# A change to a kernel

A Trainium2 kernel in Tile. Each change is traced through the code before it is run; then its result is given, and at the end why.

## The inputs

From the reference program:

~~~python
D_MODEL = 1024
BATCH = 1
SEQ = 512
DEPTH = 2
CHUNK = 64
N_META = 16
Q_BLOCK = 128
N_A = max(1, DEPTH // 2)
N_B = DEPTH - N_A
N_HEADS = 8
A_HEAD_DIM = D_MODEL // N_HEADS
A_KV_HEADS = 2
IDX_HEADS = 8
IDX_DIM = 64
TOPK_MAX = 256
A_Q = N_HEADS * A_HEAD_DIM
A_KV = A_KV_HEADS * A_HEAD_DIM
A_IDXQ = IDX_HEADS * IDX_DIM
A_SPLITS = [A_Q, A_Q + A_KV, A_Q + 2 * A_KV, A_Q + 2 * A_KV + A_IDXQ,
            A_Q + 2 * A_KV + A_IDXQ + IDX_DIM]
A_IN = A_Q + 2 * A_KV + A_IDXQ + IDX_DIM + IDX_HEADS
B_HEAD_DIM = D_MODEL // (2 * N_HEADS)
B_V_DIM = 2 * B_HEAD_DIM
B_Q = 2 * N_HEADS * B_HEAD_DIM
B_KV = 2 * N_HEADS * B_HEAD_DIM + N_HEADS * B_V_DIM
REL_BUCKETS = 32
REL_MAX_DIST = 128
D_FF = 2816
CONV_W = 3
EPS = 1e-6
NEG_INF = -1e30
FAR_CHUNK = 1 << 30
kernel_name = "yoco_dsa_diffattn_convffn_trunk"
_drawn_inputs = setup_inputs
def setup_inputs(seed: int = 0) -> dict:
    key = jax.random.key(seed)
    ks = jax.random.split(key, 26)
    f32 = jnp.float32
    def nrm(k, shape, scale):
        return jax.random.normal(k, shape, f32) * scale
    def gain(k, shape):
        return 1.0 + 0.05 * jax.random.normal(k, shape, f32)
    return {
        "x": nrm(ks[0], (BATCH, SEQ, D_MODEL), 1.0),
        "meta_tokens": nrm(ks[1], (N_META, D_MODEL), 1.0),
        "rel_table": nrm(ks[2], (REL_BUCKETS, N_HEADS), 0.5),
        "ln_attn_g": gain(ks[3], (DEPTH, D_MODEL)),
        "ln_ffn_g": gain(ks[4], (DEPTH, D_MODEL)),
        "w_in_a": nrm(ks[5], (N_A, D_MODEL, A_IN), D_MODEL ** -0.5),
        "w_o_a": nrm(ks[6], (N_A, A_Q, D_MODEL), A_Q ** -0.5),
        "qn_a": gain(ks[7], (N_A, A_HEAD_DIM)),
        "kn_a": gain(ks[8], (N_A, A_HEAD_DIM)),
        "kv_norm_g": gain(ks[9], (D_MODEL,)),
        "w_kv_b": nrm(ks[10], (D_MODEL, B_KV), D_MODEL ** -0.5),
        "kn_b": gain(ks[11], (B_HEAD_DIM,)),
        "w_q_b": nrm(ks[12], (N_B, D_MODEL, B_Q), D_MODEL ** -0.5),
        "qn_b": gain(ks[13], (N_B, B_HEAD_DIM)),
        "lam_q1": nrm(ks[14], (N_B, B_HEAD_DIM), 0.1),
        "lam_k1": nrm(ks[15], (N_B, B_HEAD_DIM), 0.1),
        "lam_q2": nrm(ks[16], (N_B, B_HEAD_DIM), 0.1),
        "lam_k2": nrm(ks[17], (N_B, B_HEAD_DIM), 0.1),
        "subln_b": gain(ks[18], (N_B, B_V_DIM)),
        "w_o_b": nrm(ks[19], (N_B, N_HEADS * B_V_DIM, D_MODEL), (N_HEADS * B_V_DIM) ** -0.5),
        "w_up": nrm(ks[20], (DEPTH, D_MODEL, 2 * D_FF), D_MODEL ** -0.5),
        "conv_w": nrm(ks[21], (DEPTH, CONV_W, 2 * D_FF), CONV_W ** -0.5),
        "conv_b": nrm(ks[22], (DEPTH, 2 * D_FF), 0.01),
        "w_down": nrm(ks[23], (DEPTH, D_FF, D_MODEL), D_FF ** -0.5),
    }
def setup_inputs(seed=0):
    import zlib
    import numpy as np
    out = dict(_drawn_inputs(seed))
    spreads = {}
    factors = {'qn_a': 4.619,
     'kn_a': 4.793,
     'lam_q1': 200.0,
     'conv_b': 4.514,
     'kn_b': 3.111,
     'qn_b': 3.179,
     'subln_b': 2.944}
    for name, (base, spread) in spreads.items():
        noise = np.random.default_rng([zlib.crc32(name.encode()), seed]).standard_normal(out[name].shape)
        drawn = base * np.exp(spread * noise) if base else spread * noise
        out[name] = __import__('jax').numpy.asarray(drawn.astype(out[name].dtype))
    for name, factor in factors.items():
        out[name] = (out[name] * factor).astype(out[name].dtype)
    return out
~~~

## The kernel

This version passes the check below. Parts that the changes do not touch are left out, as marked.

~~~python
import heapq
import math
import concourse.bass as bass
import concourse.tile as tile
from concourse import mybir
from concourse._compat import with_exitstack
from concourse.masks import make_identity
F32 = mybir.dt.float32
F32R = mybir.dt.float32r
AF = mybir.ActivationFunctionType
OP = mybir.AluOpType
PSUM = bass.MemoryType.PSUM
# ... lines 13 to 15 left out
T = 528
NM = 16
NB = 4
HN = (272, 256)
# ... lines 20 to 27 left out
C_G = 0
# ... lines 29 to 45 left out
    def tile(self, shape, dt, tag, name, bufs=None):
        return self.p.tile(shape, dt, tag=tag, name=name, bufs=self.b[tag])
class Weights:
    RAW = 3
    RING = {"w": 3, "s": 2}
    def __init__(self, nc, pool, par):
        self.nc, self.pool, self.par = nc, pool, par
        self.units, self.loads, self.raw, self.out = [], [], {}, {}
        self.loaded = self.scaled = self.ready = self.taken = self.freed = 0
        self.held = {"w": 0, "s": 0}
        self.sums, self.summed = {}, 0
        self.extra = None
    def add(self, src, n=8, m=128, g=None, lo="v", fold=None):
        self.units.append(("c", (len(self.loads),), n, m, lo))
        self.loads.append((src, n, m, g, fold))
    def add_pair(self, a, b):
        r = (len(self.loads), len(self.loads) + 1)
        for kind in ("G", "S12", "S34", "A22"):
            self.units.append((kind, r, 8, 128, "p" if kind == "A22" else "v"))
        for src in (a, b):
            self.loads.append((src, 8, 128, None, None))
    def load(self):
        src, n, m, g, fold = self.loads[self.loaded]
        raw = self.pool.tile([128, 8, 128], F32, tag="raw", name="raw", bufs=self.RAW)
        dst = raw[:, :n, :m]
        self.nc.sync.dma_start(dst if fold is None else dst.rearrange("p (a k) c -> p a k c", a=fold), src)
        self.raw[self.loaded] = raw
        self.loaded += 1
    def scale(self):
        src, n, m, g, fold = self.loads[self.scaled]
        if g is not None:
# ... lines 77 to 81 left out
    def add_up(self):
        kind, rs = self.units[self.summed][:2]
        if self.ring(kind) == "s":
            g, v = (self.raw[r] for r in rs)
            t = self.extra.tile([128, 8, 128], F32, tag="S", name="S", bufs=2)
            add = self.nc.gpsimd.tensor_tensor
            if kind == "S12":
                add(t[:, 0:4], v[:, 0:4], v[:, 4:8], op=OP.add)
                add(t[:, 4:8], t[:, 0:4], g[:, 0:4], op=OP.subtract)
                self.s2 = t[:, 4:8]
            else:
                add(t[:, 0:4], g[:, 0:4], v[:, 0:4], op=OP.subtract)
                add(t[:, 4:8], g[:, 4:8], self.s2, op=OP.subtract)
            self.sums[self.summed] = t
        self.summed += 1
    def can_add_up(self):
# ... lines 98 to 100 left out
        if self.ring(kind) == "s":
            return self.extra is not None and rs[-1] < self.scaled and len(self.sums) < 2
        return True
    def split(self):
        nc = self.nc
        kind, rs, n, m, lo = self.units[self.ready]
        ring = self.ring(kind)
        pool, tag = (self.pool, "") if ring == "w" else (self.extra, "s")
        if ring == "s":
            r = self.sums.pop(self.ready)
# ... lines 111 to 115 left out
        hi = pool.tile([128, 8, 128], F32R, tag=tag + "hi", name="hi", bufs=self.RING[ring])
        lt = pool.tile([128, 8, 128], F32R, tag=tag + "lo", name="lo", bufs=self.RING[ring])
        nc.scalar.copy(hi[:, :n, :m], r)
        eng = nc.vector if lo == "v" else nc.gpsimd
        eng.tensor_tensor(lt[:, :n, :m], r, hi[:, :n, :m].bitcast(F32), op=OP.subtract)
# ... lines 121 to 123 left out
        self.out[self.ready] = (hi, lt)
        self.held[ring] += 1
        self.ready += 1
    def can_split(self):
# ... lines 128 to 131 left out
        if ring == "s" and self.extra is None:
# ... lines 133 to 160 left out
class Trunk:
# ... lines 162 to 167 left out
    def pool(self, name, bufs=1, space=None):
        kw = {} if space is None else {"space": space}
        return self.tc.tile_pool(name=name, bufs=bufs, **kw)
    def pe(self, us):
        self.clock += us
        if self.bg is not None:
# ... lines 174 to 177 left out
    def poll(self):
        while self.later and self.later[0][0] <= self.clock:
            heapq.heappop(self.later)[2]()
        while self.bg is not None and self.credit > 0:
# ... lines 182 to 190 left out
    def fill(self, us):
        end = self.clock + us
        while self.filler is not None and self.clock < end:
            try:
                if next(self.filler) is False:
# ... lines 196 to 201 left out
    def drain(self):
        while self.filler is not None:
            c = self.clock
            self.fill(1e6)
            assert self.filler is None or self.clock > c, "filler is blocked"
    def run(self, gen):
        for _ in gen:
            self.poll()
    def mm(self, out, w, x, k, s, kw=0, kx=0, m=128, start=0, first=False, last=False):
        c0 = start if s == 0 else 0
# ... lines 212 to 215 left out
        for p, (wi, xi) in enumerate(((0, 0), (0, 1), (1, 0))):
# ... lines 217 to 219 left out
    def lin(self, x, evac, n=8, m=128, start=0, halves=(0, 1), w=None, kw=0, kx=0, done=True, tag="sp"):
        if w is None:
# ... lines 222 to 230 left out
    def halves(self, name):
        return tuple(self.ps.tile([128, 512], F32, tag="one", name=name) for _ in range(2))
# ... lines 233 to 237 left out
    def setup(self):
# ... lines 239 to 255 left out
        for s in (1, 0):
            c = slice(HO[s], HO[s] + HN[s])
# ... lines 258 to 283 left out
    def plan_weights(self):
        a, add = self.a, self.wt.add
        add(a["w_in"][16][:, :, 0:72], m=72)
        for j in range(4):
            add(a["w_in"][12 + j], lo="v" if j < 2 else "p")
        for j in range(8, 12):
            add(a["w_in"][j], lo="p")
        for j in range(8):
            add(a["w_in"][j], lo="p")
        wo = a["w_o_a"].rearrange("(a m) p k c -> a p m k c", m=2)
        for g in range(2):
            for j in range(4):
                add(wo[j][:, :, 4 * g:4 * g + 4, :], lo="p" if g == 0 else "v", fold=2)
        self.plan_ffn(0)
        for p in range(4):
            for src, j, g in self.project_order(p):
                add(a[src][j], g=C_G + 8 * g)
        for m in range(KC):
            add(a["w_o_b"][m][:, 0:6, :], n=6)
        wo = a["w_o_b"].rearrange("(a m) p k c -> a p m k c", m=4)
        for j in range(2):
            add(wo[j][:, :, 6:8, :], fold=4)
        self.plan_ffn(1)
    def project_order(self, p):
        return [("w_kv", p, 2), ("w_kv", 4 + p, 2), ("w_q", p, 3), ("w_q", 4 + p, 3),
                ("w_kv", 8 + 2 * p, 2), ("w_kv", 9 + 2 * p, 2)]
    PARTS = ((0, 6), (6, 12), (12, 17), (17, 22))
    PLAIN = 2
    def plan_ffn(self, l):
        wu, wd = self.a["w_up"][l], self.a["w_down"][l]
        for f in range(NF):
            if f < self.PLAIN:
                for e in range(2):
                    self.wt.add(wu[f + NF * e])
            else:
                self.wt.add_pair(wu[f], wu[f + NF])
            for f0, f1 in self.PARTS:
                if f == (f1 if f1 < NF else NF - 1):
                    for m in range(KC):
                        self.wt.add(wd[m][:, f0:f1, :], n=f1 - f0)
    def table(self, func, after=None):
        src = self.warm[:, 0:1] if after is None else after
        self.nc.scalar.activation(self.warm[:src.shape[0], 1:2], src, func, scale=0.0)
    def lam(self, tmp):
        nc, par = self.nc, self.par
        lam = tmp.tile([128, 4], F32, name="lam")
        junk = tmp.tile([128, 64], F32, name="junk")
        for s in range(2):
            c = C_LAM + 128 * s
            nc.vector.tensor_tensor_reduce(out=junk, in0=par[:, c:c + 64], in1=par[:, c + 64:c + 128],
                                           scale=1.0, scalar=0.0, op0=OP.mult, op1=OP.add,
                                           accum_out=lam[:, s:s + 1])
        nc.scalar.activation(lam[:, 0:2], lam[:, 0:2], AF.Exp)
        nc.vector.tensor_sub(lam[:, 2:3], lam[:, 1:2], lam[:, 0:1])
        nc.vector.tensor_scalar(self.nlam, lam[:, 2:3], 1.0, -LAM_INIT, op0=OP.mult, op1=OP.add)
    HALF_REL = ((0, 512), (512, NREL))
    def bias_table(self, ps, tmp):
        nc = self.nc
        b = ps.tile([128, 1024], F32, tag="sp", name="btab")
        for (c0, c1), oh in zip(self.HALF_REL, self.oh):
            row = tmp.tile([8, T], F32, tag="q", name="brow", bufs=16)
            n = c1 - c0
            nc.tensor.matmul(b[:8, c0:c0 + n], self.tab, oh[:, :n], start=True, stop=True)
            nc.vector.tensor_scalar(row[:, :n], b[:8, c0:c0 + n], -1.0, None, op0=OP.mult)
            nc.gpsimd.dma_start(self.nbias[:, :, c0:c1], row[:, None, :n].to_broadcast([8, 128, n]))
        self.pe(2.2)
        big = tmp.tile([64, 64], F32, name="big")
        nc.gpsimd.memset(big, BIG)
        nc.gpsimd.dma_start(
            bass.AP(tensor=self.nbias.tensor, offset=self.nbias.offset + 127 + 464,
                    ap=[[NREL - 1, 64], [128 * NREL, 8], [1, 64]]), big[:, None, :].to_broadcast([64, 8, 64]))
        nc.gpsimd.dma_start(
            self.mbias, bass.AP(tensor=self.nbias.tensor, offset=self.nbias.offset + 127 + 400,
                                ap=[[NREL - 1, 16], [128 * NREL, 8], [1, 16]]))
    def bias(self, pool, i, h, bufs):
        if i < 0:
            return self.mbias[:, h, :]
        k = n_keys(i)
        t = pool.tile([128, T], F32, tag="nb", name="nb", bufs=bufs)
        self.nc.sync.dma_start(
            t[:, :k], bass.AP(tensor=self.nbias.tensor,
                              offset=self.nbias.offset + h * 128 * NREL + 127 + 528 - k,
                              ap=[[NREL - 1, 128], [1, k]]))
        return t[:, :k]
    def xtile(self, s):
        n = HN[s] + 8 * s
        full = tuple(self.X.tile([128, 8, n], F32R, tag=f"x{w}{s}", name=f"x{w}{s}") for w in "hl")
        return tuple(t[:, :, 8 * s:] for t in full) + full
    def add_h(self, m, ps, s, start=0, whole=False):
        c0 = start if s == 0 else HO[1]
        c1 = T if s == 1 or whole else HN[0]
        self.nc.vector.tensor_tensor(self.h[m][:, c0:c1], ps[:, 240 + c0:240 + c1], self.h[m][:, c0:c1], op=OP.add)
    def norm_sum(self, tmp, s, m, start=0):
        nc = self.nc
        c0, n = (start, HN[s] - start) if s == 0 else (HO[s], HN[s])
        acc = self.acc[s][:, :n]
        if m == 0:
            nc.scalar.activation(acc, self.h[m][:, c0:c0 + n], AF.Square)
        else:
# ... lines 383 to 389 stand in the diff
        w = n // nt
        def stats():
            st = ps.tile([128, 512], F32, tag="one", name="st")
            for c in range(nt):
                nc.tensor.matmul(st[:w, 2 * c:2 * c + 2], self.acc[s][:, c * w:(c + 1) * w], self.ones,
                                 start=True, stop=True)
            r = tmp.tile([128, 16], F32, tag="nr", name="nr", bufs=2)
            nc.scalar.activation(r[:w, 0:2 * nt], st[:w, 0:2 * nt], AF.Sqrt, bias=self.eps[:w], scale=1.0 / D)
            nc.vector.reciprocal(r[:w, 8:8 + 2 * nt], r[:w, 0:2 * nt])
            self.pe(0.214 * nt)
            self.defer(0.5 * gap, lambda: apply(r))
        def apply(r):
            R = ps.tile([128, 512], F32, tag="one", name="R")
            for c in range(nt):
                nc.tensor.transpose(R[:, c * w:(c + 1) * w], r[:w, 8 + 2 * c:9 + 2 * c].to_broadcast([w, 128]),
                                    self.ident[:w, :w])
            self.pe(0.107 * nt)
            dst[s] = self.xtile(s)
            xh, xl = dst[s][:2]
            o = c0 - HO[s]
            for m in range(KC):
                xf = tmp.tile([128, T], F32, tag=self.xx[0], name="nxf", bufs=self.xx[1])
                hm = self.h[m][:, c0:c0 + n]
                if g is None:
                    nc.vector.tensor_tensor(xf[:, :n], hm, R[:, :n], op=OP.mult)
# ... lines 415 to 422 stand in the diff
        st = self.ps.tile([128, 512], F32, tag="one", name="stk")
        rhs = self.ones if groups == 1 else self.ind
        for c in range(6):
            self.nc.tensor.matmul(st[:88, 2 * c:2 * c + 2], sq[:, 88 * c:88 * (c + 1)], rhs, start=True, stop=True)
        self.pe(6 * 0.214)
        return st
    def query_stats(self, sq, rhs, blocks=range(-1, NB)):
        st = self.ps.tile([128, 512], F32, tag="one", name="stq")
        for b in blocks:
            c0, n = q_cols(b)
            c = 2 * b if b >= 0 else 8
            self.nc.tensor.matmul(st[:n, c:c + 2], sq[:, c0:c0 + n], rhs, start=True, stop=True)
        self.pe(len(blocks) * 0.214)
        return st
    def replicate(self, tmp, r, groups):
        nc = self.nc
        R = self.ps.tile([128, 1024], F32, tag="sp", name="Rk")
        if groups > 1:
            w = 128 // groups
            ex = tmp.tile([128, 6, 128], F32, tag="ex", name="ex")
            nc.gpsimd.tensor_scalar(ex[:88].rearrange("p c (g w) -> p c g w", g=groups),
                                    r[:88, :, :, None].to_broadcast([88, 6, groups, w]), 1.0, 1.0,
                                    op0=OP.mult, op1=OP.mult)
        for c in range(6):
            src = r[:88, c, 0:1].to_broadcast([88, 128]) if groups == 1 else ex[:88, c, :]
            nc.tensor.transpose(R[:, 248 + 88 * c:336 + 88 * c], src, self.ident[:88, :88])
        self.pe(6 * 0.107)
        return R[:, 248:776]
    def values(self, vp, vf, tag, dst, bufs=1):
        nc = self.nc
        vt = self.ps.tile([128, 1024], F32, tag="sp", name="vt")
        for c in range(5):
            k0, n = key_chunk(c)
            nc.tensor.transpose(vt[:n, c * 128:(c + 1) * 128], vf[:, k0:k0 + n], self.ident)
        self.pe(5 * 0.107)
        vh = vp.tile([128, 5, 128], F32R, tag=tag + "h", name="vh", bufs=bufs)
        vl = vp.tile([128, 5, 128], F32R, tag=tag + "l", name="vl", bufs=bufs)
        for n, c0, c1 in ((128, 0, 4), (16, 4, 5)):
            v = vt[:n, 128 * c0:128 * c1].rearrange("p (c d) -> p c d", d=128)
            nc.scalar.copy(vh[:n, c0:c1], v)
            nc.vector.tensor_tensor(vl[:n, c0:c1], v, vh[:n, c0:c1].bitcast(F32), op=OP.subtract)
        dst.append((vh, vl))
    def mixer_a(self):
        nc, par = self.nc, self.par
        self.xx, self.tm = ("xx", 8), ("tm", 3)
        with self.pool("ap") as ap:
            A = {"ap": ap, "ps": self.ps, "x": [None, None]}
            self.start_a(A)
            self.index_a(A)
            self.attend_a(A)
    def start_a(self, A):
        nc, ap, ps, x = self.nc, A["ap"], A["ps"], A["x"]
        wt = self.wt
        self.tab = ap.tile([32, 8], F32, name="tab")
        nc.scalar.dma_start(self.tab, self.a["table"])
        self.oh = []
        for c0, c1 in self.HALF_REL:
            self.oh.append(ap.tile([32, T], F32, tag="q", name="oh", bufs=16))
            nc.scalar.dma_start(self.oh[-1][:, :c1 - c0], self.a["onehot"][:, c0:c1])
        for s in (1, 0):
            c0, n = HO[s], HN[s]
            sq = []
            for j in range(4):
                t = ap.tile([128, 2, 272], F32, tag="q", name="nsq", bufs=16)
                nc.scalar.activation(t[:, :, :n], self.hall[:, 2 * j:2 * j + 2, c0:c0 + n], AF.Square)
                sq.append(t)
            for a, b in ((0, 1), (2, 3), (0, 2)):
                nc.vector.tensor_tensor(sq[a][:, :, :n], sq[a][:, :, :n], sq[b][:, :, :n], op=OP.add)
            nc.vector.tensor_tensor(self.acc[s], sq[0][:, 0, :n], sq[0][:, 1, :n], op=OP.add)
            self.norm(ap, s, x, C_G)
            if s == 1:
                self.flush()
                wt.pump()
        jobs = [(ps.tile([128, 1024], F32, tag="sp", name="lin"), wt.take(), m, c)
                for m, c in ((72, 0), (128, NM))]
        jobs.append((self.halves("linh"), wt.take(), 128, NM))
        self.run(self.lin_many(x, jobs, 1))
        self.flush()
        self.run(self.lin_many(x, jobs, 0))
        kp, qp, qp1 = (j[0] for j in jobs)
# ... lines 503 to 508 left out
        for b in (0, 64):
            nc.vector.tensor_tensor(klst[b:b + 64], kp[0:64, 240:768], kst[0:64].bitcast(F32), op=OP.subtract)
# ... lines 511 to 519 left out
        def evac(p):
            for e in range(2):
# ... lines 522 to 527 left out
                for u, o, n, c in parts:
                    src = u[a:a + 64, o:o + n]
                    nc.scalar.copy(t[a:a + 64, c:c + n], src)
                    nc.vector.tensor_tensor(t[b:b + 64, c:c + n], src, t[a:a + 64, c:c + n].bitcast(F32),
                                            op=OP.subtract)
                qi.append(t)
# ... lines 534 to 540 left out
    def index_a(self, A):
# ... lines 542 to 545 left out
        def kv():
            for j in range(2):
# ... lines 548 to 560 left out
                def apply(kg, r):
# ... lines 562 to 566 left out
                    nc.gpsimd.tensor_tensor(kl, kg, kh.bitcast(F32), op=OP.subtract)
                    A["k"].append((kh, kl))
# ... lines 569 to 578 left out
        for i in (3, 2, 1, 0):
            K = n_keys(i)
            W[i] = ap.tile([128, K], F32, name=f"W{i}")
            for h in range(8):
# ... lines 583 to 585 left out
                for k0, k1 in self.spans(K):
                    o = ps.tile([128, 512], F32, tag="one", name="is")[:, :k1 - k0]
# ... lines 588 to 634 left out
    def queries_a(self, A, g):
        nc, ap, ps = self.nc, A["ap"], A["ps"]
        rq = A["rq"][g] = ap.tile([128, 4, 40], F32, name=f"rq{g}")
        def evac(p, hh):
# ... lines 639 to 644 left out
            nc.vector.scalar_tensor_tensor(ql, src, self.gs[:, 0:1], qh.bitcast(F32), op0=OP.mult, op1=OP.subtract)
            A["q"].append((qh, ql))
            self.defer(1.5, lambda: stats(sq, hh))
        def stats(sq, hh):
# ... lines 649 to 651 left out
            if hh == 3:
                for n, c0, c1 in ((128, 0, 32), (16, 32, 40)):
                    v = rq[:n, :, c0:c1]
# ... lines 655 to 662 left out
    def attend_a(self, A):
# ... lines 664 to 681 left out
        def prep(j):
# ... lines 683 to 691 left out
            else:
                while A["M"][i] is None:
# ... lines 694 to 700 left out
        def score(j):
# ... lines 702 to 712 left out
            for k0, k1 in self.spans(K):
                s = ps.tile([128, 512], F32, tag="one", name="sa")[:nq, :k1 - k0]
                for p, (q, k) in enumerate(((qh, kh), (qh, kl), (ql, kh))):
# ... lines 716 to 733 left out
        def wo(g):
# ... lines 735 to 745 left out
            for a in range(3):
                if a:
                    w.append(self.wt.take())
# ... lines 749 to 755 left out
            w.append(self.wt.take())
# ... lines 757 to 763 left out
        self.after_h1 = lambda: self.norm(ap, 1, self.next_x, C_G + 8)
# ... lines 765 to 771 left out
            normalise(j - 1)
            self.fill(self.GAP_A)
        normalise(3)
        for u, (g, i) in enumerate(units):
            (c0, nq), K = q_cols(i), n_keys(i)
            chunks = [4] + list(range(i + 1))
            nch = len(chunks)
            vh, vl = A["v"][g]
            pv = None
            pend = None
            if u + 1 < len(units) and units[u + 1][0] == 1 and g == 0:
                self.drain()
                self.filler = wo(0)
            if g == 1 and u == 5:
                og[1] = [tuple(self.X.tile([128, 8, HN[s]], F32R, tag=f"x{w}{s}", name=f"x{w}{s}") for w in "hl")
                         for s in range(2)]
            for t in range(max(nch + 1, 5)):
                j = 4 * (u + 1) + t
                if t < 4:
                    prep(j + 1)
                    score(j)
                if 1 <= t <= 4:
                    normalise(j - 1)
                if pend is not None:
                    ci, c, nk, ph, pl = pend
                    if pv is None:
                        pv = ps.tile([128, 512], F32, tag="one", name="pv")
                    for p, (v, pp) in enumerate(((vh, ph), (vh, pl), (vl, ph))):
                        nc.tensor.matmul(pv[:, :4 * nq], v[:nk, c, :], pp[:nk, :, :nq],
                                         start=(ci == 0 and p == 0), stop=(ci == nch - 1 and p == 2))
                    self.pe(3 * mm_cost(4 * nq))
                    pend = None
                if t < nch:
                    c = chunks[t]
                    k0, nk = key_chunk(c)
                    pt = ps.tile([128, 4, 128], F32, tag="one", name="pt")
                    for hh in range(4):
                        nc.tensor.transpose(pt[:nk, hh, :nq], P[4 * u + hh][0][:nq, k0:k0 + nk],
                                            self.ident[:nq, :nq])
                    self.pe(4 * 0.107)
                    ph = ap.tile([128, 4, 128], F32R, tag="ph", name="ph", bufs=2)
                    pl = ap.tile([128, 4, 128], F32R, tag="pl", name="pl", bufs=2)
                    nc.scalar.copy(ph[:nk, :, :nq], pt[:nk, :, :nq])
                    nc.vector.tensor_tensor(pl[:nk, :, :nq], pt[:nk, :, :nq], ph[:nk, :, :nq].bitcast(F32),
                                            op=OP.subtract)
                    pend = (t, c, nk, ph, pl)
                elif t == nch:
                    s = int(i >= 2)
                    d0 = c0 - HO[s]
                    src = pv[:, :4 * nq].rearrange("p (h q) -> p h q", q=nq)
                    oh, ol = (z[:, 0:4, d0:d0 + nq] for z in og[g][s])
                    nc.scalar.copy(oh, src)
                    nc.vector.tensor_tensor(ol, src, oh.bitcast(F32), op=OP.subtract)
                    finished.add((g, i))
                    if u == len(units) - 1:
                        j0 = 4 * u + 3
                        self.table(AF.Sqrt, P[j0][1][:, 2:3])
                self.fill(self.GAP_A)
            if g == 1 and i == 2:
                self.filler = self.chain(self.filler, wo(1))
        self.drain()
        self.flush()
    GAP_A = 0.85
    @staticmethod
    def chain(*gens):
        for g in gens:
            if g is not None:
                yield from g
    def ffn(self, l):
        nc, par, ps = self.nc, self.par, self.ps
        st0 = 0 if l == 0 else 12
        t0 = 0 if l == 0 else NM
        n = T - t0
        wt, x = self.wt, self.next_x
        cb = C_CONV + l * 176
        cnt = [0]
        self.xx, self.tm = ("ah", 8), ("c1", 2)
        mid = (st0 + T) // 2
        N = T - mid
        with self.pool("fp") as fp:
# ... lines 852 to 876 stand in the diff
            def product(w, wk, xs, xk, c0):
                out = ps.tile([128, 512], F32, tag="one", name="pr")[:, :N]
                for k in range(4):
                    for p, (wi, xi) in enumerate(((0, 0), (0, 1), (1, 0))):
                        nc.tensor.matmul(out, w[wi][:, wk + k, :], xs[xi][:, xk + k, c0:c0 + N],
                                         start=(k == 0 and p == 0), stop=(k == 3 and p == 2))
                    self.pe(3 * mm_cost(N))
                    self.poll()
                return out
            def up_pair(f):
                def small(name):
                    return fp.tile([128, 264], F32, tag="p", name=name, bufs=8)[:, :N]
                def add(out, p, q, eng=nc.vector):
                    eng.tensor_tensor(out, p, q, op=OP.add)
                x0, x1 = x[0][2:], x[1][2:]
                ug, uv = (fp.tile([128, T], F32, tag=t, name=t, bufs=1 + (t == "uv")) for t in ("ug", "uv"))
                G = wt.take()
                P1 = product(G, 0, x0, 0, st0)
                p1 = small("p1")
                nc.scalar.copy(p1, P1)
                P2 = product(G, 4, x0, 4, st0)
                wt.done()
                add(ug[:, st0:mid], P2, p1)
                S12 = wt.take()
                P5 = product(S12, 0, TT[0], 0, 0)
                p5 = small("p5")
                nc.scalar.copy(p5, P5)
                P6 = product(S12, 4, TT[1], 0, 0)
                wt.done("s")
                u2 = small("u2")
                add(u2, P6, p1)
                u4 = small("u4")
                add(u4, u2, p5, nc.gpsimd)
                S34 = wt.take()
                P7 = product(S34, 0, TT[2], 0, 0)
                u3 = small("u3")
                add(u3, P7, u2)
                add(uv[:, mid:T], u3, p5, nc.gpsimd)
                P3 = product(S34, 4, x1, 4, mid - 264)
                wt.done("s")
                add(ug[:, mid:T], P3, u4)
                evac(ug, f, 0, 0)
                A22 = wt.take()
                P4 = product(A22, 0, TT[3], 0, 0)
                wt.done()
                add(uv[:, st0:mid], P4, u3)
                evac(uv, f, 1, 0)
            def evac(u, f, e, off=240):
                j = f + NF * e
                w0, w1, w2, b = (par[:, cb + 44 * q + j:cb + 44 * q + j + 1] for q in range(4))
                t = fp.tile([128, T], F32, tag=f"c{e}", name=f"c{e}", bufs=2)
                nc.scalar.activation(t[:, :n], u[:, off + t0:off + T], AF.Identity, bias=b, scale=w2)
                for d, w in ((1, w1), (2, w0)):
                    z = d if l == 0 else 0
                    nc.vector.scalar_tensor_tensor(t[:, z:n], u[:, off + t0 + z - d:off + T - d], w, t[:, z:n],
                                                   op0=OP.mult, op1=OP.add)
                conv[e] = t
                if e == 1:
                    c = conv[0]
                    nc.scalar.activation(c[:, :n], c[:, :n], AF.Silu)
                    nc.vector.tensor_tensor(c[:, :n], c[:, :n], t[:, :n], op=OP.mult)
                    ah = fp.tile([128, T], F32R, tag="ah", name="ah", bufs=8)
                    al = fp.tile([128, T], F32R, tag="al", name="al", bufs=8)
# ... lines 940 to 952 stand in the diff
                    nc.scalar.copy(u[:, st0:272], out[0][:, st0:272])
                    nc.scalar.copy(u[:, 272:T], out[1][:, 0:256])
                    evac(u, j // 2, j % 2, 0)
                else:
                    evac(out, j // 2, j % 2)
                wt.done()
            def part(t, c0, c1, o):
                return t[c0 == 272][:, 0:c1 - c0] if isinstance(t, tuple) else t[:, o:o + c1 - c0]
            def block(t, w, f, k, cols, first, last):
                for p, (wi, ai) in enumerate(((0, 0), (0, 1), (1, 0))):
                    for c0, c1, o in cols:
                        nc.tensor.matmul(part(t, c0, c1, o), w[wi][:, k, :], acts[f][ai][:, c0:c1],
                                         start=(first and p == 0), stop=(last and p == 2))
                for c0, c1, o in cols:
                    self.pe(3 * mm_cost(c1 - c0))
                self.poll()
            cols = ((272, 528, 512), (0, 272, 240)) if l == 0 else ((0, 512, 0),)
            def add(t, m, cols, squares):
                for c0, c1, o in cols:
                    hv = self.h[m][:, t0 + c0:t0 + c1]
                    nc.vector.tensor_tensor(hv, part(t, c0, c1, o), hv, op=OP.add)
                    if squares:
                        self.norm_sum(fp, int(c0 == 272), m)
            def down(f0, f1):
                last = f1 == NF
                squares = last and l == 0
                nf = f1 - f0
                def new():
                    cnt[0] += 1
                    if cnt[0] % 2:
                        t = ps.tile([128, 1024], F32, tag="sp", name="dn")
                    elif l == 1:
                        t = ps.tile([128, 512], F32, tag="one", name="dn")
                    else:
                        t = self.halves("dn")
                    return t, wt.take()
                groups = [(0, 1), (2,), (3,), (4,), (5,), (6, 7)] if last else [(m,) for m in range(KC)]
                for grp in groups:
                    tw = [new() for _ in grp]
                    passes = [[c] for c in cols] if squares and grp == (6, 7) else [cols]
                    if grp == (6, 7) and l == 1:
                        for (t, w), m in zip(tw, grp):
                            for k in range(nf):
                                block(t, w, f0 + k, k, cols, k == 0, k == nf - 1)
                            finish(t, m)
                        continue
                    for ci, cc in enumerate(passes):
                        for k in range(nf):
                            for t, w in tw:
                                block(t, w, f0 + k, k, cc, k == 0, k == nf - 1)
                        for (t, w), m in zip(tw, grp):
                            add(t, m, cc, squares)
                            if l == 1 and last:
                                nc.sync.dma_start(self.out[m * 128:(m + 1) * 128, :], self.h[m][:, NM:T])
                            if ci == len(passes) - 1:
                                wt.done()
                        if squares and grp == (6, 7) and ci == 0:
                            self.norm(fp, 1, self.next_x)
            def finish(t, m):
                add(t, m, cols, False)
                nc.sync.dma_start(self.out[m * 128:(m + 1) * 128, :], self.h[m][:, NM:T])
# ... lines 1014 to 1020 stand in the diff
                for e in range(2 if f < self.PLAIN else 0):
                    if (f, e) != (1, 0):
                        self.run(self.lin(x, lambda u, f=f, e=e: evac(u, f, e), start=st0, tag="sp"))
                for f0, f1 in self.PARTS[:-1]:
                    if f == f1:
                        down(f0, f1)
            if l == 0:
                self.table(AF.Sqrt, conv[0][:, 0:1])
            down(*self.PARTS[-1])
            self.flush()
            wt.extra = None
    def mixer_b(self):
        self.xx, self.tm = ("xx", 4), ("tm", 2)
        with self.pool("bp") as bp:
            self.bp = bp
            self.norm(bp, 0, self.next_x)
            self.xb = self.next_x
            self.unit = -1
            self.att = [{"of": None} for _ in range(4)]
            self.run(self.project(0))
            self.lam(bp)
            self.filler = self.chain(self.project(1), self.project(2), self.project(3), self.wo_first())
            self.fill(self.LEAD_B)
            self.next_x = [None, None]
            self.attend_b()
            self.finish_out(3, (0,))
            self.drain()
            self.flush()
            self.split_out(3, (0,))
            self.run(self.wo_last(0))
            for _ in range(2):
                self.wt.done()
    def project(self, p):
        nc, bp, par, x, r = self.nc, self.bp, self.par, self.xb, self.att[p]
        kg, sqs, st = {}, {}, {}
        rq = r["rq"] = bp.tile([128, 4, 20], F32, tag="rq", name="rq", bufs=2)
        rk = bp.tile([128, 3, 24], F32, tag="rk", name="rk", bufs=1)
        def evac_k(src, m):
            src = src[:, 240:768]
            kg[m] = bp.tile([128, T], F32, tag="kg", name="kg", bufs=2)
            sq = bp.tile([128, T], F32, tag="sq", name="sq", bufs=2)
            nc.scalar.activation(sq, src, AF.Square)
            nc.scalar.mul(kg[m], src, par[:, C_KB:C_KB + 1])
            self.defer(1.5, lambda: stats_k(m, sq))
        def stats_k(m, sq):
            st = self.token_stats(sq, 2)
            nc.vector.tensor_copy(rk[:88, 0, 12 * m:12 * m + 12], st[:88, 0:12])
        def evac_q(src, m):
            src = src[:, 240:768]
            sq = bp.tile([128, T], F32, tag="sq", name="sq", bufs=2)
            for e in range(2):
                a, b = 64 * e, 64 - 64 * e
                t = bp.tile([128, T], F32R, tag="qst", name="qst", bufs=6)
                gs = self.gs[a:a + 64, 1:2]
                nc.scalar.mul(t[a:a + 64], src[a:a + 64], gs)
                if e == 1:
                    nc.scalar.activation(sq, src, AF.Square)
                nc.vector.scalar_tensor_tensor(t[b:b + 64], src[a:a + 64], gs, t[a:a + 64].bitcast(F32),
                                               op0=OP.mult, op1=OP.subtract)
                r["q", m, e] = t
            self.defer(1.5, lambda: stats_q(m, sq))
        def stats_q(m, sq):
            st = self.query_stats(sq, self.ind)
            nc.vector.tensor_copy(rq[:, 3, 8 * m:8 * m + 8], st[:, 0:8])
            nc.vector.tensor_copy(rq[:16, 3, 16 + 2 * m:18 + 2 * m], st[:16, 8:10])
            if m == 1:
                roots()
        def roots():
            for n, c0, c1 in ((128, 0, 16), (16, 16, 20)):
                v = rq[:n, :, c0:c1]
                nc.scalar.activation(v[:, 0], v[:, 3], AF.Sqrt, bias=self.eps[:n], scale=1.0 / 64)
            nc.scalar.activation(rk[:88, 1], rk[:88, 0], AF.Sqrt, bias=self.eps[:88], scale=1.0 / 64)
            for n, c0, c1 in ((128, 0, 16), (16, 16, 20)):
                v = rq[:n, :, c0:c1]
                nc.vector.reciprocal(v[:, 1], v[:, 0])
            nc.vector.reciprocal(rk[:88, 2], rk[:88, 1])
            if p >= 2:
                self.finish_roots(p - 2)
            self.table(AF.Exp, rk[:88, 2, 0:1])
            for m in range(2):
                self.defer(1.5 + 2.0 * m, lambda m=m: apply_k(m))
        def apply_k(m):
# ... lines 1103 to 1106 left out
            for e in range(2):
# ... lines 1108 to 1111 left out
                nc.vector.tensor_tensor(kl[a:a + 64], kg[m][a:a + 64], t[a:a + 64].bitcast(F32), op=OP.subtract)
# ... lines 1113 to 1120 left out
        if p == 0:
            w = [self.wt.take() for _ in range(2)]
            t = [self.ps.tile([128, 1024], F32, tag="sp", name="lin") for _ in range(2)]
# ... lines 1124 to 1145 left out
    def attend_b(self):
        nc, bp, ps = self.nc, self.bp, self.ps
        units = self.UNITS
        N = len(units)
        order = [(u, i, m) for u, (p, e, s) in enumerate(units) for job in self.JOBS[s] for i, ms in job for m in ms]
        pos = {k: j for j, k in enumerate(order)}
# ... lines 1152 to 1175 left out
        def scores(u, i, ms):
# ... lines 1177 to 1184 left out
            if both:
                tile_ = ps.tile([128, 512], F32, tag="one", name="sb")
            for m in ms:
# ... lines 1188 to 1199 left out
                for k0, k1 in self.spans(K):
                    if both:
                        o = tile_[:nq, K * m:K * (m + 1)]
# ... lines 1203 to 1212 left out
                dst = r["ss"][:nq, 0, c:c + 1] if m == 0 else sm[:nq, 5:6]
                nc.scalar.activation(xx[:nq, :K], xx[:nq, :K], AF.Exp, bias=sm[:nq, w + 1:w + 2], scale=-1.0,
                                     accum_out=dst)
                xs.append(xx)
# ... lines 1217 to 1227 left out
        def open_pair(p):
            r = self.att[p]
            for _ in range(1000):
# ... lines 1231 to 1234 left out
            r["of"] = bp.tile([128, 2, T], F32, tag="of", name="of", bufs=4)
        def stage(u):
            if u >= N:
# ... lines 1238 to 1254 left out
        for _ in stage(0):
            self.fill(G)
        for u, (p, e, s) in enumerate(units):
# ... lines 1258 to 1264 left out
            for t in range(len(chunks) + 1):
                next(nxt, None)
                self.fill(0.5 * G)
                if pend is not None:
                    c, ph, pl, q0 = pend
                    nk = key_chunk(c)[1]
                    if pv is None:
                        pv = ps.tile([128, 512], F32, tag="one", name="pv")
                    for z, (v, y) in enumerate(((vh, ph), (vh, pl), (vl, ph))):
# ... lines 1274 to 1276 left out
                if t < len(chunks):
# ... lines 1278 to 1292 left out
                    nc.vector.tensor_tensor(pl[:nk, q0:n], pt[:nk, q0:n], ph[:nk, q0:n].bitcast(F32), op=OP.subtract)
# ... lines 1294 to 1297 left out
            for _ in nxt:
                self.fill(0.5 * G)
        self.unit = N
# ... lines 1301 to 1305 left out
    def finish_sums(self, p, halves=(1, 0)):
        nc, bp, r = self.nc, self.bp, self.att[p]
        of, ss = r["of"], r["ss"]
# ... lines 1309 to 1318 left out
        for n, c0, c1 in ((128, 2 * i0 + 2, 2 * i1 + 2), (16, 0, 2)):
            if n == 16 and 0 not in halves:
                continue
            v = ss[:n, :, c0:c1]
            nc.vector.scalar_tensor_tensor(v[:, 2], v[:, 0], EPS, v[:, 0], op0=OP.mult, op1=OP.mult)
            nc.vector.scalar_tensor_tensor(v[:, 2], v[:, 1], 1.0 / 128, v[:, 2], op0=OP.mult, op1=OP.add)
    def finish_roots(self, p, halves=(1, 0)):
        nc, r = self.nc, self.att[p]
        of, ss = r["of"], r["ss"]
        i0, i1 = (0 if 0 in halves else 2), (NB if 1 in halves else 2)
        for n, c0, c1 in ((128, 2 * i0 + 2, 2 * i1 + 2), (16, 0, 2)):
            if n == 16 and 0 not in halves:
                continue
            v = ss[:n, :, c0:c1]
# ... lines 1333 to 1346 left out
        for j, (s, e) in enumerate((s, e) for s in halves for e in range(2)):
            self.defer(1.5 + 0.7 * j, lambda e=e, s=s: scale(e, s))
    def split_out(self, p, halves=(1, 0)):
        nc = self.nc
        for s in halves:
            dst = self.y[s][0][:, 2 * p:2 * p + 2, :]
            src = self.att[p]["of"][:, :, HO[s]:HO[s] + HN[s]]
            nc.scalar.copy(dst, src)
            nc.gpsimd.tensor_tensor(self.y[s][1][:, 2 * p:2 * p + 2, :], src, dst.bitcast(F32), op=OP.subtract)
# ... lines 1356 to 1359 left out
    def wo_first(self):
# ... lines 1361 to 1379 left out
        self.ws = [self.wt.take() for _ in range(2)]
        yield from self.wo_last(1)
        self.norm(self.bp, 1, self.next_x, C_G + 32)
# ... lines 1383 to 1444 left out
~~~

## The check

Each version is built for the chip and then run in the instruction-level simulator with its race detector on. The run must end, and the outputs must be finite and agree with the reference within bounds. A version can fail by a data race, a semaphore race, a deadlock, NaN or inf, wrong values, a read of memory that it has not written, or a refusal by the build. The simulator fills memory that was never written with NaN and refuses most reads of bytes that still belong to an earlier tile. Tile gives a tile its slot at its first write; tiles of one tag take their slots in the order in which the code first writes them, while other ready work may be reordered; a deadlock over slots is found when the kernel is built.

## Change 1, to the kernel above

~~~diff
--- before.py
+++ after.py
@@ -383,7 +383,7 @@
             sq = tmp.tile([128, T], F32, tag=self.tm[0], name="nsq", bufs=self.tm[1])
             nc.scalar.activation(sq[:, :n], self.h[m][:, c0:c0 + n], AF.Square)
             nc.vector.tensor_tensor(acc, acc, sq[:, :n], op=OP.add)
-    def norm(self, tmp, s, dst, g=None, start=0, gap=1.0):
+    def norm(self, tmp, s, dst, g=None, start=0, gap=1.0, keep=None):
         nc, ps = self.nc, self.ps
         c0, n = (start, HN[s] - start) if s == 0 else (HO[s], HN[s])
         nt = 2 if s == 1 else 4
@@ -415,8 +415,10 @@
                 else:
                     nc.vector.scalar_tensor_tensor(xf[:, :n], hm, self.par[:, g + m:g + m + 1], R[:, :n],
                                                    op0=OP.mult, op1=OP.mult)
+                if keep is not None:
+                    keep.append(xf)
                 nc.scalar.copy(xh[:, m, o:o + n], xf[:, :n])
-                eng = nc.vector if m % 3 == 0 else nc.gpsimd
+                eng = nc.vector if m % 2 == 0 else nc.gpsimd
                 eng.tensor_tensor(xl[:, m, o:o + n], xf[:, :n], xh[:, m, o:o + n].bitcast(F32), op=OP.subtract)
         self.defer(gap, stats)
     def token_stats(self, sq, groups):
@@ -852,25 +854,32 @@
             acts, conv = {}, {}
             wt.extra = fp
             TT = [tuple(fp.tile([128, 4, 264], F32R, name=f"T{w}{j}") for w in "hl") for j in range(4)]
+            B, xf = {}, []
+            def pair_tile(name):
+                return fp.tile([128, T], F32, tag="al", name=name, bufs=8)[:, :2 * N].rearrange("p (k c) -> p k c", k=2)
+            def join(c0, c1, o0):
+                for g in range(2):
+                    for r in range(2):
+                        if (g, r) not in B:
+                            B[g, r] = pair_tile("b")
+                        k = slice(4 * r + 2 * g, 4 * r + 2 * g + 2)
+                        hi, lo = (x[1][2 + z][:, k, c0:c1].bitcast(F32) for z in range(2))
+                        nc.gpsimd.tensor_tensor(B[g, r][:, :, o0:o0 + c1 - c0], hi, lo, op=OP.add)
             def sums():
                 for z in range(2):
                     nc.scalar.copy(x[1][2 + z][:, :, 0:8], x[0][2 + z][:, :, 264:272])
-                def tile_(tag):
-                    return fp.tile([128, T], F32, tag=tag, name="b", bufs=8)[:, :2 * N].rearrange(
-                        "p (k c) -> p k c", k=2)
+                join(mid - 264, 8, 0)
+                def sub(out, p, q):
+                    nc.gpsimd.tensor_tensor(out, p, q, op=OP.subtract)
                 for g in range(2):
-                    b = {}
-                    for r in range(2):
-                        for c in range(2):
-                            k = slice(4 * r + 2 * g, 4 * r + 2 * g + 2)
-                            hi, lo = ((x[0][2 + z][:, k, st0:mid] if c == 0 else x[1][2 + z][:, k, mid - 264:264])
-                                      for z in range(2))
-                            t = b[r, c] = tile_("ah")
-                            (nc.vector if c else nc.gpsimd).tensor_tensor(t, hi.bitcast(F32), lo.bitcast(F32), op=OP.add)
-                    t = [tile_("al") for _ in range(4)]
-                    terms = ((b[0, 1], b[0, 0]), (b[1, 1], t[0]), (b[1, 1], b[0, 1]), (b[1, 0], t[1]))
-                    for j, (p, q) in enumerate(terms):
-                        nc.vector.tensor_tensor(t[j], p, q, op=OP.subtract)
+                    t = [pair_tile("t") for _ in range(4)]
+                    for kk in range(2):
+                        sub(t[0][:, kk], B[g, 0][:, kk], xf[2 * g + kk][:, :N])
+                    sub(t[1], B[g, 1], t[0])
+                    for kk in range(2):
+                        sub(t[3][:, kk], xf[4 + 2 * g + kk][:, :N], t[1][:, kk])
+                    sub(t[2], B[g, 1], B[g, 0])
+                    for j in range(4):
                         hi, lo = (TT[j][z][:, 2 * g:2 * g + 2, :N] for z in range(2))
                         nc.scalar.copy(hi, t[j])
                         nc.vector.tensor_tensor(lo, t[j], hi.bitcast(F32), op=OP.subtract)
@@ -940,13 +949,15 @@
                     nc.scalar.copy(ah[:, :n], c[:, :n])
                     nc.vector.tensor_tensor(al[:, :n], c[:, :n], ah[:, :n].bitcast(F32), op=OP.subtract)
                     acts[f] = (ah, al)
-            self.norm(fp, 0, x, C_G + 8 * (1 if l == 0 else 4), st0)
+            self.norm(fp, 0, x, C_G + 8 * (1 if l == 0 else 4), st0, keep=xf)
             first = [(ps.tile([128, 1024], F32, tag="sp", name="lin"), wt.take(), 128, st0) for _ in range(2)]
             first.append((self.halves("linh"), wt.take(), 128, st0))
             wt.pump()
             self.run(self.lin_many(x, first, 1))
             self.flush()
+            join(8, 264, 272 - mid)
             self.run(self.lin_many(x, first, 0))
+            sums()
             for j, (out, *_) in enumerate(first):
                 if isinstance(out, tuple):
                     u = fp.tile([128, T], F32, tag="uv", name="u", bufs=2)
@@ -1014,7 +1025,6 @@
                 wt.done()
             if l == 0:
                 self.next_x = [None, None]
-            sums()
             for f in range(1, NF):
                 if f >= self.PLAIN:
                     up_pair(f)
~~~

### Trace

1. Hunks in order.
- `norm` gains `keep=None`.
- In `apply`, each `xf` (tag `self.xx[0]`) is appended to `keep` if given, and the low split goes to `nc.vector` for even `m`, otherwise to `nc.gpsimd`.
- In `ffn`, `pair_tile` (tag "al", 8 slots) and `join` appear. `sums` now reads `B` and `xf` instead of building `b` tiles in tag "ah", and its adds and subtracts move to GpSimd.
- `norm(fp, 0, …)` gets `keep=xf`.
- `join(8, 264, 272 - mid)` is placed after `flush`, and `sums()` after the second `lin_many`, before the evacuation loop.
- The old late call of `sums()` is removed.

2. Is `xf` full when `sums` reads it? `norm` defers `stats`, which defers `apply`, and `apply` appends inside `for m in range(KC)`, giving entries 0 to 7. The body of `flush` is left out, but `self.run(self.lin_many(x, first, 0))` needs `dst[s] = self.xtile(s)` for s=0, which the same `apply` sets, and `sums()` follows that. The half-1 norm is started elsewhere without `keep`, so it adds no entries. Indices `2 * g + kk` give 0..3 and `4 + 2 * g + kk` give 4..7, all present.

3. Do the columns of `xf` match the old slice `x[0][2 + z][:, k, st0:mid]`? `apply` writes `xf[:, :n]` with n = 272 − st0, and column j stands for token st0 + j.
- Layer 0: st0 = 0, mid = 264, N = 264, n = 272. `[:, :N]` is tokens 0..263.
- Layer 1: st0 = 12, mid = 270, N = 258, n = 260. It is tokens 12..269.
Both agree with st0:mid, and N ≤ n, so no unwritten column is read. The value is the unsplit product where the old code read hi + lo, so only the split's rounding residue differs.

4. Does `join` cover all of `B`? The full half-1 tile has 264 columns, column i standing for token 264 + i.
- Layer 0: `join(8, 264, 8)` fills B columns 8..263, then `join(0, 8, 0)` fills 0..7.
- Layer 1: `join(8, 264, 2)` fills 2..257, then `join(6, 8, 0)` fills 0..1.
All N columns are written before the first `sub`. The old slice was `mid - 264:264`, the same range.

5. Who writes the sources of `join`? Columns 8..263 are the half-1 view `t[:, :, 8 * s:]` with s = 1, already used by `lin_many(x, first, 1)` before the first join. Columns 0..7 come from `nc.scalar.copy(x[1][2 + z][:, :, 0:8], x[0][2 + z][:, :, 264:272])`, traced before `join(mid - 264, 8, 0)` in `sums`. Tile orders ScalarE's write and GpSimd's read through its history of accesses. The source columns 264..271 of half 0 lie inside 12..271, which `apply` wrote.

6. Is the algebra kept? Old terms: t0 = b01 − b00, t1 = b11 − t0, t2 = b11 − b01, t3 = b10 − t1. With b[r,1] = `B[g, r]` and b[r,0] = the pair at k = 4r + 2g:
- t0 = `B[g, 0]` − `xf[2g + kk]`
- t1 = `B[g, 1]` − t0
- t3 = `xf[4 + 2g + kk]` − t1
- t2 = `B[g, 1]` − `B[g, 0]`
Signs and order of operands agree. For g=1, r=1 the slice in `join` is 6..7, matching `xf[6]` and `xf[7]`. t[3] comes before t[2], but neither feeds the other, and all four precede the loop that splits into `TT[j]`.

7. Shapes: `pair_tile` takes 2N of T = 528 columns, 528 in layer 0 (exact fit) and 516 in layer 1, viewed as [128, 2, N]. `t[0][:, kk]` is [128, N] against `xf[…][:, :N]`, also [128, N]. `join` writes [128, 2, c1 − c0] from k slices of two rows. Nothing leaves a tile.

8. Can tag "ah" deadlock? All 8 slots now stay with `xf[0..7]` until the last `sub` of `sums`. The next "ah" first write is `ah` in `evac` at e == 1, reached in the loop `for j, (out, *_) in enumerate(first)`, which comes after `sums()`. Between `apply` and `sums` the printed code has no other "ah" tile: `norm_sum` uses `self.tm`, which is "c1", and the sums' own tiles are "al". Eight live against eight slots holds. Had the old late call stayed, `evac` would have needed a ninth slot first; the move removes that.

9. Can tag "al" deadlock? First writes run B[0,0], B[0,1], B[1,0], B[1,1], then for g=0 t0, t1, t3, t2: eight live. For g=1 four more are wanted. By then B[0,0] and B[0,1] have had their last reader (t2 of g=0), and each g=0 `t[j]` frees after its `lo` subtraction. Six slots come free, four are needed. If slots were handed out strictly in rotation, t3 of g=1 would land on B[1,0], which the later t2 still reads. Tile's scheduler, however, takes slots from a free pool, so t3 takes any freed one. With that allocation the third request is met.

10. Does the engine order close a loop? GpSimd's g=1 `sub` may wait on VectorE's `lo`, which waits on ScalarE's `hi`, which waits on GpSimd's g=0 subs, all earlier in program order. The evacuation copies on ScalarE, and with them the release of the PSUM tiles of `first`, now come after `sums` in the code, but `sums` takes no PSUM tile and no weight, so it needs nothing that those release. Weight additions on GpSimd hold their own tag "S" and are capped by `len(self.sums) < 2`. No cycle appears.

11. Operands: GpSimd touches `B`, `xf`, `t`, and the x tiles, all SBUF; the Trainium skill forbids it only PSUM here. The `m % 2` rule sends m = 2 and 4 to VectorE and m = 3 to GpSimd, with `xf`, `xh`, `xl` in SBUF. All operands start at partition 0, so the warning on VectorE inputs in different quadrants does not apply. Each Q7 core reads its own 16 partitions, so the GpSimd chain of t0, t1, t3 does not cross cores.

12. Do names or later readers break? `sums()` now runs before `self.next_x = [None, None]`, and `x` is bound to the old list at the top of `ffn`, so both layers read the right tiles. `TT` is allocated before the calls, and `up_pair` reads it later. P3 reads `x1` from mid − 264 on, whose first columns `sums` has still written. SBUF gains no tag and no larger slot.

13. Weighing: no certain fault was found. The riskiest new access is the long hold of `xf` in all eight "ah" slots, closed by `sums()` standing before the loop that calls `evac`. Next is the "al" reuse for g=1, closed by the free pool. The forecast is a pass, with the remaining doubt on slot allocation.

Verdict before the run: it passes the check (chance of passing: 86 in 100).

### Result

The version passed the check.

## Why change 1 passed

A near version deadlocked:

~~~text
DeadlockException: Deadlock detected!
Tile ah_3650 (needed by I-3652, InstTensorCopy from kernel.py::949) is waiting for a slot of tag 'ah' (without tag= or offset=, a tile's tag is its name) of pool 'fp' (bufs=8); all of that tag's slots are held by nxf_3477, nxf_3481, nxf_3485, nxf_3489, nxf_3493, nxf_3497, nxf_3501, nxf_3505.
Tile hi_3851 (needed by I-3853, InstTensorCopy from kernel.py::118) is waiting for a slot of tag 'shi' of pool 'fp' (bufs=2); all of that tag's slots are held by hi_3658, hi_3662.
[cut]
~~~

From that version to this one:

~~~diff
--- before.py
+++ after.py
@@ -958,4 +958,5 @@
             join(8, 264, 272 - mid)
             self.run(self.lin_many(x, first, 0))
+            sums()
             for j, (out, *_) in enumerate(first):
                 if isinstance(out, tuple):
@@ -1025,5 +1026,4 @@
             if l == 0:
                 self.next_x = [None, None]
-            sums()
             for f in range(1, NF):
                 if f >= self.PLAIN:
~~~

The easiest place to break is tag "ah", which has 8 slots. In `apply`, `keep.append(xf)` now hands all eight `xf` tiles to `sums`, where each holds its slot until the last `sub` that reads it, and `self.xx` is `("ah", 8)`, so no slot is left. The next tile of that tag is `ah` in `evac`, first needed at j = 1 (e = 1) of the loop over `first`. The call `sums()` just before that loop reads and releases the eight.

The near version made that call only after the loop. Its message fits: `ah_3650`, needed by an `InstTensorCopy`, waits while all 8 slots belong to `nxf_3477` through `nxf_3505`. The readers that would free them came later in program order and could not run ahead: they first write the `t` tiles of tag "al", which in code order follow the `al` of `evac`, and that `al` is computed from `ah`. The second entry, `hi_3851` on 'shi', is likely a consequence: the `hi` tiles of the pair weights are consumed in `up_pair`, behind the same block.

The deciding rule, that tiles of one tag are first written in code order and a slot comes free only after its readers, rests for its first half on the statement of the check; the second half is how Tile releases a tile, and the message's list of holders agrees with it. Tag "al" also holds: g = 1 needs four slots, and six are free once the g = 0 readers are done. Columns agree too: `xf[:, :N]` covers st0 to mid, and the two `join` calls fill all N columns.

On a chip. No chip run of this version is shown, and a pass in the simulator leaves that open.

The trace in hindsight. Step 8 decided it: it counted eight live `xf` against eight "ah" slots and foresaw the ninth request that the near version's message shows. Two false steps, neither of which changes the verdict. Step 8 keeps all eight slots "until the last `sub` of `sums`": `xf[0]` and `xf[1]` are last read by t0 of g = 0, and the last `sub`, t2 of g = 1, reads no `xf`. Step 1 says of `sums` that "its adds and subtracts move to GpSimd". The subtraction into `lo` stays on `nc.vector`, and the adds for c = 0 were already on `nc.gpsimd`. Step 10 uses VectorE for `lo` correctly. Recounted, step 9's six free and four needed, and step 3's N = 264 and 258, hold. The pass settles the doubt on "al" allocation: no cycle is found. Step 2 rested on the left-out bodies of `flush` and `lin_many`, step 5 on `lin_many`.

To carry over. When a change keeps temporary tiles for a later reader, count them against the tag's `bufs` and, where they fill it, check that the last reader of one of them stands in the code before the next first write of that tag, or does not depend on that write, here `ah` in `evac`.
